# A change to a kernel

A Trainium2 kernel in raw Bass. Each change is traced through the code before it is run; then its result is given, and at the end why.

## The inputs

From the reference program:

~~~python
D_MODEL = 1024
BATCH = 1
SEQ = 512
DEPTH = 1
POOL_WINDOWS = (2, 4, 8, 16)
POOL_WIDTH = D_MODEL // 2
POOL_GROUP = POOL_WIDTH // len(POOL_WINDOWS)
HEAD_DIM = 64
N_HEADS = (D_MODEL // 2) // HEAD_DIM
N_KV_HEADS = 2
ATTN_WIDTH = N_HEADS * HEAD_DIM
KV_WIDTH = N_KV_HEADS * HEAD_DIM
WINDOW = 128
BLOCK = 128
ROPE_THETA = 500000.0
ROT_DIM = HEAD_DIM // 4
MIX_WIDTH = POOL_WIDTH + ATTN_WIDTH
IN_WIDTH = POOL_WIDTH + ATTN_WIDTH + 2 * KV_WIDTH
D_FF = 2816
EPS = 1e-6
NEG_INF = -1e30
NSA_HEADS = 8
NSA_KV_GROUPS = 2
NSA_GROUP = NSA_HEADS // NSA_KV_GROUPS
NSA_WIDTH = NSA_HEADS * HEAD_DIM
NSA_KV_WIDTH = NSA_KV_GROUPS * HEAD_DIM
CMP_BLOCK = 32
CMP_STRIDE = 16
CMP_SPAN = CMP_BLOCK // CMP_STRIDE
CMP_HIDDEN = 256
SLC_BLOCK = 64
SLC_RATIO = SLC_BLOCK // CMP_STRIDE
SLC_TOPK = 16
OVERLAP_W = (1, 2, 2, 2, 1)
WINDOW_2 = 512
WIN_QBLOCK = 128
REL_BUCKETS = 32
REL_MAX_DIST = 128
RWKV_HEADS = 8
RWKV_WIDTH = RWKV_HEADS * HEAD_DIM
LORA_W = 64
LORA_A = 64
def setup_inputs(seed=0):
    out = dict(first_inputs(seed))
    for name, value in second_inputs(seed + 1).items():
        if name != "x":
            out[name + "_2"] = value
    return out
def setup_inputs(seed=0):
    import zlib
    import numpy as np
    out = dict(_drawn_inputs(seed))
    spreads = {}
    factors = {'sinks': 6.346,
     'ffn2_post': 3.291,
     'q_norm_g_2': 8.0,
     'k_norm_g_2': 8.0,
     'cmp_pe_k_2': 8.0,
     'cmp_pe_v_2': 5.617,
     'rwkv_w2_2': 7.624,
     'rwkv_a0_2': 7.147,
     'rwkv_k_k_2': 24.587,
     'rwkv_k_a_2': 4.198,
     'rwkv_ln_g_2': 3.003,
     'rwkv_ln_b_2': 52.203,
     'conv_b_2': 8.0,
     'rel_bias_2': 7.447}
    for name, (base, spread) in spreads.items():
        noise = np.random.default_rng([zlib.crc32(name.encode()), seed]).standard_normal(out[name].shape)
        drawn = base * np.exp(spread * noise) if base else spread * noise
        out[name] = jnp.asarray(drawn.astype(out[name].dtype))
    for name, factor in factors.items():
        out[name] = (out[name] * factor).astype(out[name].dtype)
    return out
~~~

## The kernel

This version passes the check below. Parts that the changes do not touch are left out, as marked.

~~~python
import math
from contextlib import ExitStack
import concourse.bass as bass
from concourse import mybir
F32 = mybir.dt.float32
F32R = mybir.dt.float32r
I32 = mybir.dt.int32
ACT = mybir.ActivationFunctionType
ALU = mybir.AluOpType
P = 128
S = 512
D = 1024
# ... lines 13 to 15 left out
KF = FF // P
EPS = 1e-6
NH = 8
HD = 64
C = 64
NCH = S // C
KAPPA = math.exp(-0.5)
# ... lines 23 to 26 left out
RING = 4
# ... lines 28 to 32 left out
FIRST = {}
_n = 0
for _stage, _count in STREAM:
    FIRST[_stage] = _n
# ... lines 37 to 43 left out
COL = {}
_n = 0
for _name, _count in PARAMS:
    COL[_name] = _n
    _n += _count
# ... lines 49 to 55 stand in the diff
RSQRTS = (("ffn1_in", 1), ("ffn1_post", 1), ("mix_in", 1), ("pool_in", 1), ("attn_in", 1), ("wout_post", 1),
          ("ffn2_in", 1), ("ffn2_post", 1), ("nsa_in", 1), ("head", 7), ("kk", 4), ("gn", 4), ("conv_in", 1))
# ... lines 58 to 82 left out
def build(nc, x, positions, params, const, mix_const, w_pool, w_ffn1_gu, w_ffn1_down, w_in, w_out, w_ffn2_gu,
          w_ffn2_down, w_nsa, nsa_const, rel_bias, distance_code, cmp_pe, cmp_w1, cmp_w2,
          w_rwkv, rwkv_const, rwkv_w2a2, rwkv_g2, w_gates, w_merge, w_out_2, w_conv_up, w_conv_down, out):
    with ExitStack() as ctx:
        def sb(name, shape, dt=F32):
            return ctx.enter_context(nc.sbuf_tensor(name, shape, dt))
        sems = {}
        def sem(name):
            name = SHARED.get(name, (name, 0))[0]
            if name not in sems:
                sems[name] = ctx.enter_context(nc.semaphore(name))
            return sems[name]
        def nth(name, count):
            return sem(name), count + SHARED.get(name, (name, 0))[1]
# ... lines 97 to 104 stand in the diff
        x_place = ctx.enter_context(nc.sbuf_tensor("x_place", [P, KD * S], F32))
        prm = sb("prm", [P, NPARAM])
        cst = sb("cst", [P, 2, P])
# ... lines 108 to 112 left out
        sq = sb("sq", [P, 2, S])
        acc = sb("acc", [P, S])
        rstd = sb("rstd", [P, S])
        tmp = sb("tmp", [P, 2, S])
        rcs = sb("rcs", [P, 6 * C + P + C])
        level = [rcs[:, C * i:C * (i + 1)] for i in range(6)]
# ... lines 119 to 124 stand in the diff
            h_hi = scope.enter_context(nc.sbuf_tensor("h_hi", [P, KD, S], F32R))
            h_lo = scope.enter_context(nc.sbuf_tensor("h_lo", [P, KD, S], F32R))
        with ExitStack() as scope:
# ... lines 128 to 142 left out
        with ExitStack() as scope:
            def in_a(name, shape, dt=F32):
                return scope.enter_context(nc.sbuf_tensor(name, shape, dt))
# ... lines 146 to 165 left out
        with ExitStack() as scope:
            with ExitStack() as early:
                def in_e(name, shape, dt=F32):
                    return early.enter_context(nc.sbuf_tensor(name, shape, dt))
# ... lines 170 to 200 left out
        def by_tile(x):
            return x.rearrange("p (n t) -> p n t", n=NT)
# ... lines 203 to 212 left out
        def param(name, k=0):
            return prm[:, COL[name] + k:COL[name] + k + 1]
        with ExitStack() as scope:
            pin = in_a("pin", [P, 14, S])
            yl = in_a("yl", [P, 4, S])
            bonus = in_a("bonus", [P, 4, S])
            pair_sets = [rw_pair_set(in_a, "0", KK0, MOD0), odd_set]
            with ExitStack() as early:
                late_stage = early.enter_context(nc.sbuf_tensor("late_stage", [P, LATE, S], F32))
# ... lines 222 to 229 stand in the diff
        with ExitStack() as scope:
            m_hi, m_lo = in_a("m_hi", [P, KD, S], F32R), in_a("m_lo", [P, KD, S], F32R)
# ... lines 232 to 240 left out
        def _(sp):
# ... lines 242 to 244 left out
            sp.dma_start(prm[:, :], params).then_inc(sem("params_in"), 16)
            def load(c, s, source, width=CHUNK, first=False):
                if not first:
                    sp.wait_ge(*nth("w_split", c - RING + 1))
                sp.dma_start(w_raw[:, s, 0:width], source).then_inc(sem(f"w_in{s}"), 16)
            def stream(c0, n, source, first=False):
                if first:
                    for u in range(RING):
                        load(u, u, source(u), first=True)
                with sp.Fori(1 if first else 0, n // RING) as i:
                    for u in range(RING):
                        load(i * RING + (c0 + u), (c0 + u) % RING, source(i * RING + u))
                for u in range(n - n % RING, n):
                    load(c0 + u, (c0 + u) % RING, source(u))
# ... lines 259 to 297 left out
            sp.dma_start(rcs[:, :], rwkv_const[:, 2 * S:]).then_inc(sem("rwkv_small_in"), 16)
            sp.dma_start(mask4[:, :], rwkv_const[:, 0:S]).then_inc(sem("rwkv_small_in"), 16)
            sp.dma_start(reset[:, :], rwkv_const[:, S:2 * S]).then_inc(sem("rwkv_small_in"), 16)
            sp.dma_start(w2a2[:, :], rwkv_w2a2).then_inc(sem("rwkv_small_in"), 16)
# ... lines 302 to 304 left out
            for group in range(2):
                sp.wait_ge(*nth(f"fill_out{group}", 16 * sum(f // 4 % 2 == group for f in range(NFILL - LATE))))
# ... lines 307 to 333 left out
        def _(pool):
            def split(c, turn, s, width=CHUNK, first=False):
                pool.wait_ge(*nth(f"w_in{s}", (turn + 1) * 16))
                if not first:
                    pool.wait_ge(*nth("w_used", c - RING + 1))
# ... lines 339 to 341 left out
                nc.gpsimd.tensor_tensor(w_lo[:, s, 0:width], raw, w_hi[:, s, 0:width].bitcast(F32),
                                        ALU.subtract).then_inc(sem("w_split"), 1)
            def stream(c0, n, first=False):
                if first:
                    for u in range(RING):
                        split(u, 0, u, first=True)
                with pool.Fori(1 if first else 0, n // RING) as i:
                    for u in range(RING):
                        v = c0 + u
                        split(i * RING + v, i + v // RING, v % RING)
                for u in range(n - n % RING, n):
                    v = c0 + u
                    split(v, v // RING, v % RING)
# ... lines 355 to 365 left out
            stream(FIRST["w_out"], KD)
            stream(FIRST["ffn2_up"], 2 * KF)
            stream_down(FIRST["ffn2_down"])
# ... lines 369 to 375 stand in the diff
                        if k == 1:
                            pool.wait_ge(*nth("mats_ready", 2 * m + half + 1))
                        elif k >= 3:
                            pool.wait_ge(*nth("level_x", 10 * m + 2 * (k - 3) + half + 1))
                        nc.gpsimd.tensor_tensor(OT[:, k % 2, units_of(half), :]
                                                .rearrange("p (n e) t -> p n e t", e=2),
# ... lines 382 to 387 stand in the diff
                    .then_inc(sem("oA_rounded"), 1)
                pool.wait_ge(*nth("oA_rounded", m + 1))
                nc.gpsimd.tensor_tensor(o_lo[:, m, :], oA2[:, m, :], o_hi[:, m, :].bitcast(F32), ALU.subtract)\
# ... lines 391 to 400 left out
        def _(pe):
            def chunk(c, s, k0, k1, rhs_hi, rhs_lo, dst, start, stop, each=None, w0=None, also=None,
                      shift=0):
                w0 = k0 if w0 is None else w0
# ... lines 405 to 466 left out
            def attend_window(n, g, unit):
                keys = slice(max(0, n - 1) * P, (n + 1) * P)
# ... lines 469 to 598 left out
            def fill(n=1):
                for f in range(filled[0], filled[0] + n):
                    if f == NFILL - 1:
                        pe.wait_ge(*nth("fill_read", NFILL - LATE + 1))
                    elif 4 <= f <= NFILL - LATE:
                        pe.wait_ge(*nth("fill_read", f - 3 if f < 14 else f))
                    chunk(FIRST["rwkv"] + f, (FIRST["rwkv"] + f) % RING, 0, KD, h_hi, h_lo,
                          bank[fill_bank(f)][:, :], True, True).then_inc(sem("w_used"), 1)
                filled[0] += n
# ... lines 608 to 731 left out
            fill()
            for u, (n, g) in enumerate(units):
                if u + 1 < len(units):
# ... lines 735 to 761 stand in the diff
                    n = 2 * half + i
                    for j, src in enumerate((Bh, Kh)):
                        at = slice(i * 4 * C + j * 2 * C, i * 4 * C + (j + 1) * 2 * C)
                        for e, c in DIAGONALS:
                            rows, tok = half_rows(e), slice(n * P + c * C, n * P + c * C + C)
                            last = nc.tensor.matmul(bank[HALF_BANKS[half][e]][half_rows(c), at], src[rows, tok],
                                                    AR[rows, n, :, half_rows(c)], start=True, stop=True,
                                                    skip_group_check=True)
                last.then_inc(sem("rw_scores"), 1)
# ... lines 771 to 777 stand in the diff
                    if part:
                        pe.wait_ge(*nth("rw_tok", 4 * m + 1))
                    for n in range(NT):
                        last = nc.tensor.transpose(bank[6 + i % 2][:, n * P:(n + 1) * P], srcs[i][:, n, :], ident)
                    last.then_inc(sem("rw_turned"), 1)
            def rw_turn_a(m):
                AR = pair_sets[m % 2][2]
                pe.wait_ge(*nth("rw_tok", 4 * m + 2))
# ... lines 786 to 791 left out
                last.then_inc(sem("rw_turned"), 1)
            def level_start(m, half):
                pe.wait_ge(*nth("level_start", 2 * m + half + 1))
                for i in range(2):
                    n = 2 * half + i
                    for e in range(2):
                        for c in range(2):
                            rows, at = half_rows(c), slice((2 * i + e) * C, (2 * i + e) * C + C)
                            nc.tensor.matmul(bank[TURN_BANKS[half]][rows, at], DT[rows, 2 * n + e, :], eye2[rows, :],
                                             start=True, stop=True, skip_group_check=True)
                    for c, e in DIAGONALS:
                        rows = half_rows(c)
                        last = nc.tensor.matmul(bank[HALF_BANKS[half][c]][half_rows(e), i * C:i * C + C],
                                                eye2[rows, :], DT[rows, 2 * n + e, :], start=True, stop=True,
                                                skip_group_check=True)
                last.then_inc(sem("level_turned"), 1)
            def keyed_values(m):
                Vt = pair_sets[m % 2][6]
                pe.wait_ge(*nth("rw_tok", 4 * m + 3))
# ... lines 811 to 843 left out
            def level_dt(m, k, half):
# ... lines 845 to 849 left out
                for u in range(4 * half, 4 * half + 4):
                    for e in range(2):
                        rows = half_rows(e)
# ... lines 853 to 887 stand in the diff
                    pe.wait_ge(*nth("rw_tok", 4 * m + 4))
                    for i in range(2):
                        n = 2 * half + i
                        for e, c in DIAGONALS:
                            rows = half_rows(e)
                            last = nc.tensor.matmul(bank[HALF_BANKS[half][e]][half_rows(c), i * P:i * P + P],
                                                    DT[rows, 2 * n + c, :],
# ... lines 895 to 902 stand in the diff
                    tiles = [(bank[c][half_rows(e), :], bank[2 + c][half_rows(e), :], half_rows(c), half_rows(e), e,
# ... lines 904 to 919 left out
                    for qm, yn, tok, rows, e, ug in tiles:
# ... lines 921 to 928 stand in the diff
                pe.wait_ge(*nth("state", 2 * c))
# ... lines 930 to 946 left out
            pe.wait_ge(*nth("walk_read", 2 * (NCH - 1)))
# ... lines 948 to 961 left out
            def project_b(m):
                c = FIRST["merge"] + m
                chunk(c, c % RING, 4, 8, o_hi, o_lo, bank[2 * (m % 4) + 1][:, :], True, True,
                      "o_ready" if m == 0 else None, w0=0).then_inc(sem("w_used"), 1)
# ... lines 966 to 991 left out
        def _(act):
            def logs():
                nc.scalar.preload_act_table_set("natural_log_exp_and_others")
            def round_h(tag, k0, n):
                for k in range(n):
                    act.wait_ge(*nth(tag + "_h32", k + 1))
                    nc.scalar.activation(h_hi[:, k0 + k, :], tmp[:, k % 2, :], ACT.Copy).then_inc(sem(tag + "_h_hi"), 1)
            def inv_rms(tag, ready, count, n=D, b=0):
# ... lines 1000 to 1003 left out
                nc.scalar.activation(rstd[:, :], rstd[:, :], ACT.Exp, scale=-0.5).then_inc(sem(tag + "_rstd"), 1)
# ... lines 1005 to 1015 left out
            def norm_ahead(tag, gain, x_ready, b=4):
                logs()
                for k in range(KD):
# ... lines 1019 to 1023 left out
                    nc.scalar.activation(sq[:, k % 2, :], xT[:, k, :], ACT.Square).then_inc(sem(tag + "_in_sq"), 1)
                inv_rms(tag + "_in", tag + "_in_sq_used", KD, b=b)
            def ffn_up(tag):
                nc.scalar.preload_act_table(ACT.Silu)
                with act.Fori(0, KF // 2) as i:
                    for u in range(2):
                        act.wait_ge(*nth(tag + "_gate_scaled", 2 * i + u + 1))
                        nc.scalar.activation(tmp[:, u, :], tmp[:, u, :], ACT.Silu).then_inc(sem(tag + "_silu"), 1)
            def copy_out(tag, c0, per, y):
                logs()
                for m in range(KD):
# ... lines 1035 to 1037 left out
                    nc.scalar.activation(sq[:, m % 2, :], bank[4 + m % 4][:, :], ACT.Square).then_inc(sem(tag + "_sq"), 1)
# ... lines 1039 to 1085 left out
            def pool_squares(k0):
                for k in range(k0, k0 + 2):
# ... lines 1088 to 1090 left out
                    nc.scalar.activation(sq[:, k % 2, :], mixed[:, k, :], ACT.Square).then_inc(sem("pool_in_sq"), 1)
# ... lines 1092 to 1110 left out
            for m in range(KD):
# ... lines 1112 to 1114 left out
                nc.scalar.activation(sq[:, m % 2, :], mixed[:, m, :], ACT.Square).then_inc(sem("wout_sq"), 1)
# ... lines 1116 to 1129 left out
            def fill_out(n=1):
                for f in range(filled[0], filled[0] + n):
                    act.wait_ge(*nth("w_used", FIRST["rwkv"] + f + 1))
                    late = f - NFILL + LATE
                    if f == 0:
                        act.wait_ge(*nth("x_out", 16))
                    elif f >= 8 and f % 4 == 0 and late < 0:
                        act.wait_ge(*nth(f"fill_out{f // 4 % 2}", 64 * (f // 8)))
                    place = stage[:, f % 8, :] if late < 0 else late_stage[:, late, :]
                    nc.scalar.activation(place, bank[fill_bank(f)][:, :], ACT.Copy).then_inc(sem("fill_read"), 1)
                    act.wait_ge(*nth("fill_read", f + 1))
                    act.dma_start(fill_dram.ap()[:, f * S:(f + 1) * S], place)\
                        .then_inc(sem("fill_late" if late >= 0 else f"fill_out{f // 4 % 2}"), 16)
                filled[0] += n
            def head_rms(i, width=S):
# ... lines 1145 to 1147 left out
                nc.scalar.activation(tmp[:, i % 2, 0:width], bank[i % 2][:, 0:width], ACT.Ln, bias=param("eps"),
                                     scale=1.0 / HD).then_inc(sem("head_ln"), 1)
# ... lines 1150 to 1163 left out
            for v in range(2):
# ... lines 1165 to 1167 left out
                if v == 0:
# ... lines 1169 to 1172 left out
                    nc.scalar.activation(sq[:, 0, 0:2 * NCMP], kcn[:, :], ACT.Square).then_inc(sem("head_sq"), 1)
# ... lines 1174 to 1218 left out
            for u, (n, g) in enumerate(units):
                if u + 1 < len(units):
# ... lines 1221 to 1255 stand in the diff
                to = pair_sets[m % 2][3][:, :, :, 1, :] if i == 3 else \
                    pair_sets[m % 2][4 + i][:, :, :].rearrange("p n (e d) -> p n e d", e=2)
# ... lines 1258 to 1268 stand in the diff
                                         bank[TURN_BANKS[half]][:, 0:4 * C].rearrange("p (u t) -> p u t", u=4),
                                         ACT.Copy).then_inc(sem("d_ready"), 1)
                    nc.scalar.activation(by_bank(DT[:, units_of(half), :]), two_banks(HALF_BANKS[half][0], 2 * C),
                                         ACT.Copy).then_inc(sem(f"dt_ready{half}"), 1)
# ... lines 1273 to 1280 stand in the diff
                        nc.scalar.activation(by_bank(Dm[:, units_of(0), :]), two_banks(HALF_BANKS[0][0], 2 * C),
                                             ACT.Copy).then_inc(sem("d_ready"), 1)
# ... lines 1283 to 1285 left out
                                         ACT.Copy).then_inc(sem("dt_ready0"), 1)
                    if k < 5:
# ... lines 1288 to 1311 stand in the diff
                g = flat(gates[:, 4 * i:4 * i + 4, :])
                nc.scalar.activation(g, g, ACT.Sigmoid).then_inc(sem("merge_gate"), 1)
            logs()
            for m in range(4):
                act.wait_ge(*nth("gn_centred", m + 1))
                nc.scalar.activation(gn_work[m], yl[:, m, :], ACT.Square).then_inc(sem("gn_sq"), 1)
# ... lines 1318 to 1321 left out
            for m in range(4):
                act.wait_ge(*nth("gn_ln", m + 1))
                nc.scalar.activation(gn_work[m], gn_work[m], ACT.Exp, scale=-0.5).then_inc(sem("gn_rstd"), 1)
            norm_ahead("conv", "ffn_norm", "conv_x_ready")
            nc.scalar.preload_act_table(ACT.Silu)
            with act.Fori(0, KF // 2) as i:
                for u in range(2):
                    p = 2 * i + u
                    for v in range(2):
                        w, bias = (prm[:, bass.ds(p + (COL[n] + KF * v), 1)] for n in ("conv_w2", "conv_b"))
# ... lines 1332 to 1335 left out
                    nc.scalar.activation(bank[2 * u + 1][:, :], tmp[:, 1, :], ACT.Silu).then_inc(sem("conv_silu"), 1)
        @block.vector
        def _(dve):
            def pre_norm(tag, gain, ready, src=xT, k0=0, n=KD, done=0):
                dve.wait_ge(*nth(tag + "_in_rstd", 1))
                def rest(k):
                    dve.wait_ge(*nth(tag + "_h_hi", k + 1))
                    nc.vector.tensor_tensor(h_lo[:, k0 + k, :], tmp[:, k % 2, :], h_hi[:, k0 + k, :].bitcast(F32),
                                            ALU.subtract).then_inc(sem(ready), 1)
# ... lines 1345 to 1381 left out
            def sum_out(tag):
                nc.vector.memset(acc[:, :], 0.0).then_inc(sem(tag + "_acc_zero"), 1)
                dve.wait_ge(*nth(tag + "_acc_zero", 1))
                for m in range(KD):
# ... lines 1386 to 1388 left out
                    nc.vector.tensor_tensor(acc[:, :], acc[:, :], sq[:, m % 2, :], ALU.add).then_inc(sem(tag + "_acc"), 1)
            def post_norm(tag, gain, factor, y, after=None):
                dve.wait_ge(*nth(tag + "_post_rstd", 1))
                dve.wait_ge(*nth(tag + "_y_read", KD))
                for k in range(KD):
# ... lines 1394 to 1396 left out
                    nc.vector.scalar_tensor_tensor(xT[:, k, :], tmp[:, k % 2, :], factor, xT[:, k, :],
                                                   ALU.mult, ALU.add).then_inc(sem(tag + "_x_ready"), 1)
# ... lines 1399 to 1416 left out
            step = [0]
            def link(ins):
                step[0] += 1
                ins.then_inc(sem("angle_step"), 1)
                dve.wait_ge(*nth("angle_step", step[0]))
            a0, a1, a2 = (ang[:, i, :] for i in range(3))
# ... lines 1423 to 1595 left out
            def link(ins):
                chain[0] += 1
                ins.then_inc(sem("cmp_step"), 1)
                dve.wait_ge(*nth("cmp_step", chain[0]))
            for v in range(2):
# ... lines 1601 to 1607 left out
                nc.vector.tensor_tensor(t, t, x, ALU.add).then_inc(sem("gelu_arg"), 1)
# ... lines 1609 to 1643 left out
            def nsa_weights(n, g, unit):
                def link(ins):
                    wstep[0] += 1
                    ins.then_inc(sem("nsa_weight_step"), 1)
                    dve.wait_ge(*nth("nsa_weight_step", wstep[0]))
# ... lines 1649 to 1670 left out
            def link(ins):
                steps[0] += 1
                ins.then_inc(sem("rw_step"), 1)
                dve.wait_ge(*nth("rw_step", steps[0]))
            def mix(j):
                for i, (a, _) in enumerate(RW_GROUPS):
                    if j == a:
                        dve.wait_ge(*nth(f"pin_in{i}", 16))
                if j:
                    dve.wait_ge(*nth("mixed_in", j))
                c = RW_ORDER[j]
                x, d = pin[:, c, :], tmp[:, 1, :]
                nc.vector.tensor_scalar(d[:, 0:1], x[:, 0:1], -1.0, None, ALU.mult)
# ... lines 1684 to 1735 stand in the diff
                for half in range(2):
                    dve.wait_ge(*nth("rw_scores", 2 * m + half + 1))
# ... lines 1738 to 1746 left out
                    link(nc.vector.tensor_tensor(to.rearrange("p (n e) t -> p n e t", e=2),
                                                 mats[:, 2 * half:2 * half + 2, :, 0, :],
                                                 level[0].unsqueeze(1).unsqueeze(1).to_broadcast([P, 2, 2, C]),
                                                 ALU.mult))
# ... lines 1751 to 1758 stand in the diff
                        nc.vector.tensor_tensor(by_bank(X[:, units_of(half), :]), two_banks(HALF_BANKS[half][0], 2 * C),
                                                eye2.unsqueeze(1).unsqueeze(1).to_broadcast([P, 2, 2, C]), ALU.add)\
# ... lines 1761 to 1769 stand in the diff
                nc.vector.tensor_tensor(by_chunk(pin[:, m, :]), q_m[:, 0, :, :, :],
                                        AR[:, :, 1, :].rearrange("p n (c t) -> p c n t", c=2), ALU.add)
# ... lines 1772 to 1776 left out
            dve.wait_ge(*nth("rw_head_sum", 8))
            for c in range(NCH):
# ... lines 1779 to 1792 left out
                if c:
                    for e in range(2):
# ... lines 1795 to 1797 left out
                        nc.vector.tensor_tensor(y, y, bank[e][rows, 0:4 * HD].rearrange("p (m i) -> p m i", m=4),
                                                ALU.add).then_inc(sem("walk_read"), 1)
            dve.wait_ge(*nth("walk_read", 2 * (NCH - 1)))
# ... lines 1801 to 1814 left out
            for m in range(KD):
                dve.wait_ge(*nth("w_used", FIRST["merge"] + m + 1))
# ... lines 1817 to 1821 left out
                nc.vector.tensor_tensor(m_hi[:, m, :], sq[:, 0, :], sq[:, 1, :], ALU.add).then_inc(sem("gates_used"), 1)
# ... lines 1823 to 1835 left out
            def conv_pair(i):
                for u in range(2):
# ... lines 1838 to 1854 left out
                    nc.vector.tensor_tensor(hi, tmp[:, 0, :], gate, ALU.mult).then_inc(sem("conv_a32"), 1)
                    nc.vector.tensor_tensor(value, tmp[:, 0, :], gate, ALU.mult).then_inc(sem("conv_a32"), 1)
# ... lines 1857 to 1868 left out
def _layouts(inputs):
# ... lines 1870 to 1880 left out
    cols = lambda name: columns(one[name].reshape(-1))
# ... lines 1882 to 1885 left out
    values = {
# ... lines 1887 to 1889 left out
        "g_pool": cols("g_pool"), "g_attn": cols("g_attn"), "sinks": np.tile(one["sinks"], (P, 1)),
# ... lines 1891 to 1925 left out
    before, upto = s < t, s <= t
    levels = [(s >> (k + 1) == t >> (k + 1)) & ((s >> k) % 2 == 0) & ((t >> k) % 2 == 1) for k in range(6)]
    reset = np.tile(np.arange(S) % C != 0, (P, 1))
# ... lines 1929 to 1932 left out
    merge = np.concatenate([blocks(one["w_proj_a_2"]), blocks(one["w_proj_b_2"])], 2)
# ... lines 1934 to 1965 left out
~~~

## The check

Each version is built for the chip and then run in the instruction-level simulator with its race detector on. The run must end, and the outputs must be finite and agree with the reference within bounds. A version can fail by a data race, a semaphore race, a deadlock, NaN or inf, wrong values, a read of memory that it has not written, or a refusal by the build. The simulator fills memory that was never written with NaN and refuses most reads of bytes that still belong to an earlier tile. The race detector takes semaphore waits and drains, with what follows from them, as order. Queue order serves between TensorE's matmuls and transposes, except in the row-tile case below; on another engine it does not order a compute instruction's write after an earlier compute instruction's read, whatever the distance. It also counts as data races, when nothing orders them, two engines on one PSUM bank and 32-partition quadrant, reads included; two matmuls from different row tiles of one tiling mode into one bank and quadrant; and two Pool instructions in which different Q7 cores both read or both write the same 16 partitions, the cores being counted from each operand's start partition. A wait on an engine's compute instruction covers its earlier compute instructions. Most reads of SBUF or PSUM bytes last written under another tensor's name are refused, padding included.

## Change 1, to the kernel above

~~~diff
--- before.py
+++ after.py
@@ -49,7 +49,6 @@
 NPARAM = _n
 RW_ORDER = (12, 13, 0, 4, 8, 1, 5, 9, 2, 6, 10, 3, 7, 11)
 RW_GROUPS = ((0, 2), (2, 5), (5, 8), (8, 11), (11, 14))
-PREPARE_AT = {4: 1, 5: 2, 6: 4, 8: 6}
 NFILL, LATE = 14 + 2 * KD, 7
 NUNIT = 2 * NT
 NORMS = (("ffn1", KD), ("mix", KD), ("pool", 4), ("attn", 4), ("ffn2", KD), ("nsa", KD), ("conv", KD))
@@ -97,8 +96,9 @@
         with ExitStack() as scope:
             xT = scope.enter_context(nc.sbuf_tensor("xT", [P, KD, S], F32))
         with ExitStack() as scope:
-            KK0, MOD0, SG, RATE, CUM, UPTO = (scope.enter_context(nc.sbuf_tensor(n, [P, S], F32))
-                                            for n in ("KK0", "MOD0", "SG", "RATE", "CUM", "UPTO"))
+            KK0, MOD0, SG0, CUM = (scope.enter_context(nc.sbuf_tensor(n, [P, S], F32))
+                                   for n in ("KK0", "MOD0", "SG0", "CUM"))
+            decay = scope.enter_context(nc.sbuf_tensor("decay", [P, NCH, 1 + C], F32))
             UG = scope.enter_context(nc.sbuf_tensor("UG", [P, 2, 4, P], F32))
         with ExitStack() as scope:
             stage = scope.enter_context(nc.sbuf_tensor("stage", [P, 8, S], F32))
@@ -119,6 +119,7 @@
         head_ones2, eye2 = rcs[:, 6 * C:6 * C + P], rcs[:, 6 * C + P:]
         w2a2 = sb("w2a2", [P, 4 * P])
         PC = sb("PC", [P, 4, NCH])
+        keep = sb("keep", [P, 4])
         psum = ctx.enter_context(nc.psum_tensor("bank", [P, 8, S], F32))
         bank = [psum[:, i, :] for i in range(8)]
         with ExitStack() as scope:
@@ -222,8 +223,10 @@
             mats = in_a("mats", [P, NT, 2, 4, C])
             Dm, DT, X = (in_a(n, [P, 2 * NT, C]) for n in ("Dm", "DT", "X"))
             OT = in_a("OT", [P, 2, 2 * NT, C])
+            sig = in_a("sig", [P, 7, S])
         g2 = UG[:, 0, :, :].rearrange("p a b -> p (a b)")
-        PREV, INV = SG, CUM
+        SG, RATE = [SG0[:, :]] + [sig[:, m, :] for m in range(3)], [sig[:, 3 + m, :] for m in range(4)]
+        PREV, UPTO, INV = decay[:, :, 0:C], decay[:, :, 1:], CUM
         gn_work = [sq[:, 0, :], sq[:, 1, :], tmp[:, 0, :], tmp[:, 1, :]]
         mask4, reset = rstd, acc
         state = sq[:, :, 0:4 * HD].rearrange("p s (m i) -> p s m i", m=4)
@@ -369,7 +372,10 @@
             stream(FIRST["nsa"], 11)
             stream(FIRST["rwkv"], 14)
             stream(FIRST["gates"], 2 * KD)
-            stream(FIRST["merge"], RING)
+            def rate_over_decay(m):
+                pool.wait_ge(*nth("decays", 2 * (m + 1)))
+                nc.gpsimd.tensor_tensor(RATE[m], RATE[m], INV[:, :], ALU.mult).then_inc(sem("rate_over_decay"), 1)
+            rate_over_decay(0)
             for m in range(4):
                 for k in range(1, 6):
                     for half in range(2):
@@ -382,6 +388,9 @@
                                                 mats[:, 2 * half:2 * half + 2, :, 0, :],
                                                 level[k].unsqueeze(1).unsqueeze(1).to_broadcast([P, 2, 2, C]),
                                                 ALU.mult).then_inc(sem("level_mask"), 1)
+                    if k == 4 and m < 3:
+                        rate_over_decay(m + 1)
+            stream(FIRST["merge"], RING)
             pool.wait_ge(*nth("oA_in", 16))
             for m in range(4):
                 nc.gpsimd.tensor_tensor(o_hi[:, m, :], oA2[:, m, :], one[:, 0:1].to_broadcast([P, S]), ALU.mult)\
@@ -735,27 +744,29 @@
                     nsa_scores(*units[u + 1], u + 1)
                 fill()
                 nsa_weigh(n, g, u)
-            def rw_prepare(m, step):
-                cols = slice(m * P, (m + 1) * P)
-                if step == 1:
-                    pe.wait_ge(*nth("lora_in", 1))
-                    if m:
-                        pe.wait_ge(*nth("rw_tok", 4 * m))
-                    nc.tensor.matmul(bank[6][:, :], w2a2[0:64, cols], pin[0:64, 12, :], start=True, stop=True)
-                    nc.tensor.matmul(bank[7][:, :], w2a2[64:128, cols], pin[64:128, 12, :], start=True, stop=True)\
-                        .then_inc(sem("lora"), 1)
-                elif step == 3:
-                    pe.wait_ge(*nth("lora_read", m + 1))
-                    pe.wait_ge(*nth("rw_square", m + 1))
-                    nc.tensor.matmul(bank[6][:, :], head_ones2, sq[:, 0, :], start=True, stop=True)\
-                        .then_inc(sem("rw_head_sum"), 1)
-                    pe.wait_ge(*nth("rk_product", m + 1))
-                    nc.tensor.matmul(bank[7][:, :], head_ones2, sq[:, 1, :], start=True, stop=True)\
-                        .then_inc(sem("rw_head_sum"), 1)
+            def lora(m):
+                cols, b = slice(m * P, (m + 1) * P), 6 - 2 * (m % 2)
+                if m >= 2:
+                    pe.wait_ge(*nth("lora_read", m - 1))
+                nc.tensor.matmul(bank[b][:, :], w2a2[0:64, cols], pin[0:64, 12, :], start=True, stop=True)
+                nc.tensor.matmul(bank[b + 1][:, :], w2a2[64:128, cols], pin[64:128, 12, :], start=True, stop=True)\
+                    .then_inc(sem("lora"), 1)
+            def head_sums(m):
+                pe.wait_ge(*nth("rw_square", m + 1))
+                nc.tensor.matmul(bank[6][:, :], head_ones2, sq[:, 0, :], start=True, stop=True)\
+                    .then_inc(sem("rw_head_sum"), 1)
+                pe.wait_ge(*nth("rk_product", m + 1))
+                nc.tensor.matmul(bank[7][:, :], head_ones2, sq[:, 1, :], start=True, stop=True)\
+                    .then_inc(sem("rw_head_sum"), 1)
             pe.wait_ge(*nth("rwkv_small_in", 4 * 16))
-            for step in range(1, 6):
-                fill(2 if step < 3 else 1)
-                rw_prepare(0, step)
+            fill(3)
+            pe.wait_ge(*nth("lora_in", 1))
+            for m in range(4):
+                lora(m)
+            pe.wait_ge(*nth("lora_read", 4))
+            fill(1)
+            head_sums(0)
+            fill(3)
             def rw_scores(m, half):
                 Bh, Kh, AR = pair_sets[m % 2][:3]
                 for i in range(2):
@@ -771,7 +782,6 @@
             def rw_turn(m, part):
                 Bh, Kh, AR = pair_sets[m % 2][:3]
                 if part == 0:
-                    pe.wait_ge(*nth("hats", 4 * (m + 1)))
                     pe.wait_ge(*nth("bonus_done", m + 1))
                 srcs = (by_tile(Bh[:, :]), by_tile(Kh[:, :]), by_tile(pin[:, 8 + m, :]))
                 for i in ((0, 1), (2,))[part]:
@@ -853,35 +863,36 @@
                         last = nc.tensor.matmul(bank[TURN_BANKS[half]][rows, u % 4 * C:u % 4 * C + C], X[rows, u, :],
                                                 DT[rows, u, :], start=True, stop=True, skip_group_check=True)
                 last.then_inc(sem("level_dt"), 1)
-            rw_turn(0, 0)
-            rw_turn(0, 1)
             for m in range(4):
                 AtV, Bt, Kt, Vt = pair_sets[m % 2][3:]
+                pe.wait_ge(*nth("hats", 5 * (m + 1)))
                 rw_scores(m, 0)
+                rw_turn(m, 0)
                 if m:
                     pe.wait_ge(*nth("chunk_terms_read", m))
                 rw_scores(m, 1)
+                rw_turn(m, 1)
                 rw_turn_a(m)
                 if m:
                     pe.wait_ge(*nth("chunk_terms_copied", m))
                 level_start(m, 0)
-                level_start(m, 1)
+                if m < 3:
+                    pe.wait_ge(*nth("rw_tok", 4 * m + 4))
+                    head_sums(m + 1)
                 for k in range(1, 6):
                     level_x(m, k, 0)
                     if k > 1:
                         level_dt(m, k - 1, 1)
+                    else:
+                        level_start(m, 1)
                     level_x(m, k, 1)
                     if k == 1:
                         keyed_values(m)
-                        if m < 3:
-                            rw_prepare(m + 1, 1)
                     if k < 5:
                         level_d(m, k, 0)
                     level_dt(m, k, 0)
                     if k < 5:
                         level_d(m, k, 1)
-                    if m < 3:
-                        rw_prepare(m + 1, k + 1)
                 level_dt(m, 5, 1)
                 for half in range(2):
                     pe.wait_ge(*nth(f"dt_ready{half}", 6 * m + 6))
@@ -895,8 +906,6 @@
                                                     AtV[rows, n, c, :, :].rearrange("p a i -> p (a i)"), start=True,
                                                     stop=True, skip_group_check=True)
                     last.then_inc(sem("ug"), 1)
-                if m < 3:
-                    rw_turn(m + 1, 0)
                 pe.wait_ge(*nth("ug_read", 2 * m + 2))
                 for n in range(NT):
                     first, second = slice(n * C, n * C + C), slice((NT + n) * C, (NT + n) * C + C)
@@ -921,8 +930,6 @@
                         last = nc.tensor.matmul(yn[:, second], Kt[tok, n, rows], Vt[tok, n, rows], start=False,
                                                 stop=True, skip_group_check=True)
                 last.then_inc(sem("chunk_terms"), 1)
-                if m < 3:
-                    rw_turn(m + 1, 1)
             pe.wait_ge(*nth("chunk_terms_copied", 4))
             pe.wait_ge(*nth("chunk_terms_read", 4))
             for c in range(1, NCH):
@@ -1221,35 +1228,49 @@
                     nsa_exps(*units[u + 1], u + 1)
                 fill_out()
                 nsa_copies(n, g, u)
-            def rw_prepare(m, step):
-                if step == 1:
-                    act.wait_ge(*nth("lora", m + 1))
-                    nc.scalar.activation(SG[:, :], bank[6][:, :], ACT.Sigmoid, bias=param("w0", m))
-                    nc.scalar.activation(RATE[:, :], bank[7][:, :], ACT.Sigmoid, bias=param("a0", m))\
-                        .then_inc(sem("lora_read"), 1)
-                elif step == 2:
-                    act.wait_ge(*nth("kk", m + 1))
-                    if m:
-                        act.wait_ge(*nth("rw_head_sum", 2 * m))
-                    nc.scalar.activation(sq[:, 0, :], pair_sets[m % 2][0][:, :], ACT.Square).then_inc(sem("rw_square"), 1)
-                elif step == 3:
-                    act.wait_ge(*nth("cumulative", m + 1))
-                    nc.scalar.activation(UPTO[:, :], CUM[:, :], ACT.Exp, scale=-KAPPA).then_inc(sem("decays"), 1)
-                    nc.scalar.activation(PREV[:, :], PREV[:, :], ACT.Exp, scale=-KAPPA).then_inc(sem("decays"), 1)
-                    act.wait_ge(*nth("decays", 3 * m + 2))
-                    nc.scalar.activation(INV[:, :], CUM[:, :], ACT.Exp, scale=KAPPA).then_inc(sem("decays"), 1)
-                elif step == 5:
-                    act.wait_ge(*nth("kk_sum", m + 1))
-                    nc.scalar.activation(tmp[:, 0, :], tmp[:, 0, :], ACT.Ln, scale=65536.0).then_inc(sem("kk_ln"), 1)
-                    act.wait_ge(*nth("kk_ln", m + 1))
-                    nc.scalar.activation(tmp[:, 0, :], tmp[:, 0, :], ACT.Exp, bias=param("ln_256"), scale=-0.5)\
-                        .then_inc(sem("kk_rstd"), 1)
+            def sigmoids(m):
+                b = 6 - 2 * (m % 2)
+                act.wait_ge(*nth("lora", m + 1))
+                nc.scalar.activation(SG[m], bank[b][:, :], ACT.Sigmoid, bias=param("w0", m))
+                nc.scalar.activation(RATE[m], bank[b + 1][:, :], ACT.Sigmoid, bias=param("a0", m))\
+                    .then_inc(sem("lora_read"), 1)
+            def key_rates(m):
+                KK, MOD = pair_sets[m % 2][:2]
+                act.wait_ge(*nth("lora_read", m + 1))
+                act.wait_ge(*nth("keep_ready", 1))
+                nc.scalar.activation(MOD[:, :], RATE[m], ACT.Identity, bias=keep[:, m:m + 1], scale=param("k_a", m))\
+                    .then_inc(sem("key_rate"), 1)
+                act.wait_ge(*nth("mixed_in", 3 * m + 5))
+                if m:
+                    act.wait_ge(*nth("rw_head_sum", 2 * m - 1))
+                nc.scalar.activation(sq[:, 0, :], pin[:, 4 + m, :], ACT.Square, scale=param("k_k", m))\
+                    .then_inc(sem("rw_square"), 1)
+            def decays(m):
+                act.wait_ge(*nth("cumulative", m + 1))
+                nc.scalar.activation(UPTO, CUM[:, :].rearrange("p (c t) -> p c t", t=C), ACT.Exp, scale=-KAPPA)\
+                    .then_inc(sem("decays"), 1)
+                act.wait_ge(*nth("decays", 2 * m + 1))
+                nc.scalar.activation(INV[:, :], CUM[:, :], ACT.Exp, scale=KAPPA).then_inc(sem("decays"), 1)
+            def key_norm(m):
+                act.wait_ge(*nth("kk_sum", m + 1))
+                nc.scalar.activation(tmp[:, 0, :], tmp[:, 0, :], ACT.Ln, scale=65536.0).then_inc(sem("kk_ln"), 1)
+                act.wait_ge(*nth("kk_ln", m + 1))
+                nc.scalar.activation(tmp[:, 0, :], tmp[:, 0, :], ACT.Exp, bias=param("ln_256"), scale=-0.5)\
+                    .then_inc(sem("kk_rstd"), 1)
+            fill_out(2)
             act.wait_ge(*nth("mixed_in", 2))
             nc.scalar.activation(pin[:, 13, :], pin[:, 13, :], ACT.Sigmoid)
             nc.scalar.activation(pin[0:64, 12, :], pin[0:64, 12, :], ACT.Tanh).then_inc(sem("lora_in"), 1)
-            for step in range(1, 6):
-                rw_prepare(0, step)
-                fill_out((1, 1, 1, 1, 3)[step - 1])
+            fill_out(1)
+            for m in range(4):
+                sigmoids(m)
+            logs()
+            key_rates(0)
+            decays(0)
+            fill_out(1)
+            key_norm(0)
+            key_rates(1)
+            fill_out(3)
             flat = lambda x: x.rearrange("p a b -> p (a b)")
             def rw_turned(m, i):
                 act.wait_ge(*nth("rw_turned", 4 * m + i + 1))
@@ -1258,11 +1279,10 @@
                 b = bank[7 if i == 3 else 6 + i % 2][:, :].rearrange("p (n e d) -> p n e d", n=NT, e=2)
                 nc.scalar.activation(to, b, ACT.Copy).then_inc(sem("rw_tok"), 1)
             by_bank = lambda x: x.rearrange("p (n b) t -> p b n t", b=2)
-            for i in range(3):
-                rw_turned(0, i)
             for m in range(4):
                 AtV = pair_sets[m % 2][3]
-                rw_turned(m, 3)
+                for i in range(4):
+                    rw_turned(m, i)
                 for half in range(2):
                     act.wait_ge(*nth("level_turned", 2 * m + half + 1))
                     nc.scalar.activation(Dm[:, units_of(half), :],
@@ -1273,8 +1293,6 @@
                 act.wait_ge(*nth("akv", m + 1))
                 nc.scalar.activation(AtV[:, :, :, 0, :].rearrange("p n c t -> p c n t"), two_banks(2, 4 * C), ACT.Copy)\
                     .then_inc(sem("akv_read"), 1)
-                if m < 3:
-                    rw_prepare(m + 1, 1)
                 for k in range(1, 6):
                     if k < 5:
                         act.wait_ge(*nth("level_d", 8 * m + 2 * (k - 1) + 1))
@@ -1288,24 +1306,23 @@
                         act.wait_ge(*nth("level_d", 8 * m + 2 * (k - 1) + 2))
                         nc.scalar.activation(by_bank(Dm[:, units_of(1), :]), two_banks(HALF_BANKS[1][0], 2 * C),
                                              ACT.Copy).then_inc(sem("d_ready"), 1)
-                    if m < 3:
-                        rw_prepare(m + 1, k + 1)
+                    if k == 1 and m < 3:
+                        key_norm(m + 1)
+                    elif k == 2 and m < 3:
+                        decays(m + 1)
+                    elif k == 4 and m < 2:
+                        key_rates(m + 2)
                 for half in range(2):
                     act.wait_ge(*nth("ug", 2 * m + half + 1))
                     nc.scalar.activation(UG[:, half, :, :].rearrange("p (i e) t -> p e i t", e=2),
                                          psum[:, HALF_BANKS[half][0]:HALF_BANKS[half][0] + 2, 0:2 * P]
                                          .rearrange("p e (i t) -> p e i t", i=2), ACT.Copy).then_inc(sem("ug_read"), 1)
-                if m < 3:
-                    rw_turned(m + 1, 0)
-                    rw_turned(m + 1, 1)
                 act.wait_ge(*nth("chunk_terms", m + 1))
                 by_chunk = lambda x: x.rearrange("p (n c t) -> p c n t", n=NT, c=2)
                 y_n = psum[:, 2:4, :].rearrange("p c (j n t) -> p j c n t", j=2, n=NT)
                 nc.scalar.activation(by_chunk(yl[:, m, :]), y_n[:, 0, :, :, :], ACT.Copy)
                 nc.scalar.activation(by_chunk(pin[:, 8 + m, :]), y_n[:, 1, :, :, :], ACT.Copy)\
                     .then_inc(sem("chunk_terms_copied"), 1)
-                if m < 3:
-                    rw_turned(m + 1, 2)
             nc.scalar.preload_act_table(ACT.Sigmoid)
             act.wait_ge(*nth("gates_in", 16))
             for i in range(4):
@@ -1684,52 +1701,66 @@
                 link(nc.vector.tensor_tensor(d[:, 1:], x[:, 0:S - 1], x[:, 1:], ALU.subtract))
                 nc.vector.scalar_tensor_tensor(x, d, param("mu", c), x, ALU.mult, ALU.add)\
                     .then_inc(sem("mixed_in"), 1)
-            def rw_prepare(m, step):
-                r_, k_, v_ = pin[:, m, :], pin[:, 4 + m, :], pin[:, 8 + m, :]
+            def decay_sum(m):
+                dve.wait_ge(*nth("lora_read", m + 1))
+                nc.vector.tensor_tensor_scan(CUM[:, :], reset[:, :], SG[m], 0.0, ALU.mult, ALU.add)\
+                    .then_inc(sem("cumulative"), 1)
+            def keys(m):
+                MOD = pair_sets[m % 2][1]
+                dve.wait_ge(*nth("key_rate", m + 1))
+                dve.wait_ge(*nth("mixed_in", 3 * m + 5))
+                link(nc.vector.tensor_tensor(MOD[:, :], MOD[:, :], pin[:, 4 + m, :], ALU.mult))
+                nc.vector.scalar_tensor_tensor(sq[:, 1, :], pin[:, m, :], param("r_k", m), MOD[:, :], ALU.mult,
+                                               ALU.mult).then_inc(sem("rk_product"), 1)
+            def sums_out(m):
+                dve.wait_ge(*nth("rw_head_sum", 2 * m + 2))
+                nc.vector.tensor_scalar(tmp[:, 0, :], bank[6][:, :], 1e-24, None, ALU.max).then_inc(sem("kk_sum"), 1)
+                nc.vector.tensor_tensor(bonus[:, m, :], bank[7][:, :], pin[:, 8 + m, :], ALU.mult)\
+                    .then_inc(sem("bonus_done"), 1)
+            by_chunk3 = lambda x: x.rearrange("p (c t) -> p c t", t=C)
+            chunks_of = lambda x: x.rearrange("p n (c t) -> p n c t", t=C)
+            of_tiles = lambda x: x.rearrange("p (n c) t -> p n c t", c=2)
+            def decayed(m):
+                MOD, AR = pair_sets[m % 2][1:3]
+                dve.wait_ge(*nth("decays", 2 * (m + 1)))
+                nc.vector.tensor_tensor(chunks_of(AR[:, :, 1, :]), of_tiles(by_chunk3(pin[:, m, :])), of_tiles(UPTO),
+                                        ALU.mult).then_inc(sem("hats"), 1)
+                nc.vector.tensor_tensor(MOD[:, :], MOD[:, :], INV[:, :], ALU.mult).then_inc(sem("hats"), 1)
+            def removal(m):
                 KK, MOD, AR = pair_sets[m % 2][:3]
-                if step == 1:
-                    dve.wait_ge(*nth("mixed_in", 3 * m + 5))
-                    nc.vector.tensor_scalar(KK[:, :], k_, param("k_k", m), None, ALU.mult).then_inc(sem("kk"), 1)
-                elif step == 2:
-                    dve.wait_ge(*nth("lora_read", m + 1))
-                    link(nc.vector.tensor_tensor_scan(CUM[:, :], reset[:, :], SG[:, :], 0.0, ALU.mult, ALU.add))
-                    nc.vector.tensor_tensor(PREV[:, :], CUM[:, :], SG[:, :], ALU.subtract)\
-                        .then_inc(sem("cumulative"), 1)
-                    link(nc.vector.tensor_scalar(MOD[:, :], RATE[:, :], 1.0, param("k_a", m), ALU.subtract,
-                                                 ALU.mult))
-                    link(nc.vector.scalar_tensor_tensor(MOD[:, :], MOD[:, :], 1.0, k_, ALU.add, ALU.mult))
-                    nc.vector.scalar_tensor_tensor(sq[:, 1, :], r_, param("r_k", m), MOD[:, :], ALU.mult, ALU.mult)\
-                        .then_inc(sem("rk_product"), 1)
-                elif step == 4:
-                    dve.wait_ge(*nth("rw_head_sum", 2 * m + 2))
-                    nc.vector.tensor_scalar(tmp[:, 0, :], bank[6][:, :], 1e-24, None, ALU.max)\
-                        .then_inc(sem("kk_sum"), 1)
-                    nc.vector.tensor_tensor(bonus[:, m, :], bank[7][:, :], v_, ALU.mult)\
-                        .then_inc(sem("bonus_done"), 1)
-                elif step == 6:
-                    dve.wait_ge(*nth("decays", 3 * (m + 1)))
-                    dve.wait_ge(*nth("kk_rstd", m + 1))
-                    link(nc.vector.tensor_tensor(KK[:, :], KK[:, :], tmp[:, 0, :], ALU.mult))
-                    link(nc.vector.scalar_tensor_tensor(AR[:, :, 0, :], by_tile(KK[:, :]), -1.0, by_tile(PREV[:, :]),
-                                                        ALU.mult, ALU.mult))
-                    nc.vector.tensor_tensor(AR[:, :, 1, :], by_tile(r_), by_tile(UPTO[:, :]), ALU.mult)\
-                        .then_inc(sem("hats"), 1)
-                    link(nc.vector.tensor_tensor(KK[:, :], KK[:, :], RATE[:, :], ALU.mult))
-                    nc.vector.tensor_tensor(KK[:, :], KK[:, :], INV[:, :], ALU.mult).then_inc(sem("hats"), 1)
-                    nc.vector.tensor_tensor(MOD[:, :], MOD[:, :], INV[:, :], ALU.mult).then_inc(sem("hats"), 1)
-                    nc.vector.tensor_copy(PC[:, m, :], UPTO[:, C - 1::C]).then_inc(sem("hats"), 1)
-                    dve.wait_ge(*nth("hats", 4 * (m + 1)))
+                dve.wait_ge(*nth("kk_rstd", m + 1))
+                dve.wait_ge(*nth("decays", 2 * (m + 1)))
+                link(nc.vector.scalar_tensor_tensor(KK[:, :], pin[:, 4 + m, :], param("k_k", m), tmp[:, 0, :], ALU.mult,
+                                                    ALU.mult))
+                nc.vector.scalar_tensor_tensor(chunks_of(AR[:, :, 0, :]), of_tiles(by_chunk3(KK[:, :])), -1.0,
+                                               of_tiles(PREV), ALU.mult, ALU.mult).then_inc(sem("hats"), 1)
+            def replacement(m):
+                KK = pair_sets[m % 2][0]
+                dve.wait_ge(*nth("rate_over_decay", m + 1))
+                nc.vector.tensor_tensor(KK[:, :], KK[:, :], RATE[m], ALU.mult).then_inc(sem("hats"), 1)
+                nc.vector.tensor_copy(PC[:, m, :], decay[:, :, C]).then_inc(sem("hats"), 1)
+                dve.wait_ge(*nth("hats", 5 * (m + 1)))
             def level_dt_out(m, k):
                 dve.wait_ge(*nth("level_dt", 10 * m + 2 * k))
                 nc.vector.tensor_copy(DT[:, units_of(1), :],
                                       bank[TURN_BANKS[1]][:, 0:4 * C].rearrange("p (u t) -> p u t", u=4))\
                     .then_inc(sem("dt_ready1"), 1)
-            for j in range(14):
+            nc.vector.memset(decay[:, :, 0:1], 1.0)
+            nc.vector.tensor_scalar(keep[:, :], prm[:, COL["k_a"]:COL["k_a"] + 4], -1.0, 1.0, ALU.mult, ALU.add)\
+                .then_inc(sem("keep_ready"), 1)
+            for j in range(5):
                 mix(j)
-                if j in PREPARE_AT:
-                    rw_prepare(0, PREPARE_AT[j])
+            decay_sum(0)
+            keys(0)
+            mix(5)
+            decayed(0)
+            mix(6)
+            sums_out(0)
+            mix(7)
+            removal(0)
+            keys(1)
+            replacement(0)
             by_bank = lambda x: x.rearrange("p (n b) t -> p b n t", b=2)
-            dve.wait_ge(*nth("mixed_in", 14))
             dve.wait_ge(*nth("fill_late", 16 * LATE))
             for m in range(4):
                 AR = pair_sets[m % 2][2]
@@ -1751,8 +1782,6 @@
                     nc.vector.tensor_tensor(DT[:, units_of(half), :], to,
                                             eye2.unsqueeze(1).to_broadcast([P, 4, C]), ALU.add)\
                         .then_inc(sem("level_start"), 1)
-                if m < 3:
-                    rw_prepare(m + 1, 1)
                 for k in range(1, 6):
                     for half in range(2):
                         dve.wait_ge(*nth("level_x", 10 * m + 2 * (k - 1) + half + 1))
@@ -1761,9 +1790,15 @@
                             .then_inc(sem("level_x_read"), 1)
                         if half == 0 and k > 1:
                             level_dt_out(m, k - 1)
-                    if m < 3:
-                        rw_prepare(m + 1, k + 1)
+                    if m < 2 and k < 4:
+                        mix(7 + 3 * m + k)
+                    if m < 3 and k < 5:
+                        (sums_out, decay_sum, decayed, removal)[k - 1](m + 1)
                 level_dt_out(m, 5)
+                if m < 3:
+                    replacement(m + 1)
+                if m < 2:
+                    keys(m + 2)
                 dve.wait_ge(*nth("chunk_terms", m + 1))
                 by_chunk = lambda x: x.rearrange("p (n c t) -> p c n t", n=NT, c=2)
                 q_m = psum[:, 0:2, :].rearrange("p c (j n t) -> p j c n t", j=2, n=NT)
~~~

### Trace

**Step 1, hunks in order.**
- Constants: PREPARE_AT goes.
- Scope at the base of x_place: six [P,S] tensors become KK0, MOD0, SG0, CUM plus `decay` [P,8,65]; UG moves down.
- `keep` [P,4] is new.
- `sig` [P,7,S] follows OT; SG and RATE become lists, PREV and UPTO become views of `decay`.
- Pool: `rate_over_decay(m)`, and the merge stream goes after the level masks.
- PE: `lora` in banks 6/7 and 4/5, `head_sums` in 6/7, fills 3+1+3; turns move into the loop; `level_start(m, 1)` and the `rw_tok` wait move.
- ACT: `sigmoids`, `key_rates`, `decays`, `key_norm`; fill_out 2+1+1+3; turned copies move.
- DVE: `decay_sum`, `keys`, `sums_out`, `decayed`, `removal`, `replacement`; a `decay` memset and `keep`; mixes 8 to 13 move into the loop.

**Step 2, hats and decays counts.** `decayed` raises hats by 2, `removal` by 1, `replacement` by 2: 5 per m, matching `5 * (m + 1)` on PE and DVE. `decays` raises its semaphore by 2 per m, matching `2 * (m + 1)` in `decayed`, `removal` and Pool. Both counts agree.

**Step 3, does Pool overwrite RATE[m] before ACT reads it?** Pool multiplies RATE[m] in place after decays 2(m+1). On ACT, `key_rates(0)` precedes `decays(0)`; `key_rates(1)` precedes the loop and `decays(1)` is at m=0, k=2; `key_rates(2)` is at m=0, k=4 and `decays(2)` at m=1, k=2. A wait on an ACT activation covers the earlier ones, so the read is always done.

**Step 4, reuse of CUM and UPTO.** `decay_sum(1)` at m=0, k=2 overwrites CUM, whose readers as INV were Pool's `rate_over_decay(0)` and DVE's MOD product. `replacement(0)` waits `rate_over_decay` 1, then hats 5. Both readers are finished. ACT then writes UPTO for m=1 only after `cumulative` 2, which comes after that same hats wait, so the PC copy and the PREV read of m=0 are finished too. For m=2 the order repeats through `replacement(1)` at the end of m=0.

**Step 5, sq and tmp.** `keys(1)` writes sq[:,1,:] after `sums_out(0)` waited rw_head_sum 2. ACT's square for m=1 writes sq[:,0,:] after rw_head_sum 1, the sum over that half. `mix` uses tmp[:,1,:] while `key_norm` uses tmp[:,0,:]. These close on the quoted waits.

**Step 6, lora banks.** `lora(2)` rewrites 6/7 after lora_read 1, `lora(3)` rewrites 4/5 after lora_read 2. PE waits lora_read 4 before the next fill. Whether late fills 23 to 25 sit in banks 4 or 5 depends on `fill_bank`, which is left out; nothing is concluded there.

**Step 7, the memset's address.** The scopes of xT, of KK0 and its group, and of `stage` all open and close before x_place is allocated, so they share one base. KK0 starts at 0, MOD0 at 2048, SG0 at 4096, CUM at 6144, `decay` at 8192. `stage` has eight slots of 2048 bytes, so slot 4 is bytes 8192 to 10239. `decay[:, c, 0]` is at 8192 + 260c, so c = 0 to 7 reaches byte 10012 and its word. All eight words lie in slot 4 of `stage`. The question is whether slot 4 is free when `nc.vector.memset(decay[:, :, 0:1], 1.0)` is issued.

**Step 8, who uses slot 4.** NFILL is 14 + 16 = 30, LATE is 7, so fills 0 to 22 go to `stage[:, f % 8, :]`. Slot 4 serves f = 4, 12 and 20. ACT's fill_out after the unit loop totals 2+1+1+3 = 7, the late ones, so f=22 falls at u=7 and f=20 at u=5. Each `fill_out` copies the bank to its slot and then starts `act.dma_start(fill_dram...)`, which reads the slot and raises fill_out1 for f=20.

**Step 9, who waits for that DMA.** ACT waits a fill_out semaphore only where `f >= 8 and f % 4 == 0 and late < 0`. At f=20 it waits fill_out1 at 64 * 2 = 128, which is f = 4 to 7 and 12 to 15. No later staged fill takes that branch, and late ones never do. On fill_out1 the DMA of f=20 is therefore awaited only by SP: `sp.wait_ge(*nth(f"fill_out{group}", ...))`, with group 1 holding 11 fills, 176. An ACT compute instruction that follows the dma_start says nothing by itself about the DMA's completion; the Trainium skill's "DMA: Bandwidth & Descriptors" makes only the full semaphore count mean that the transfer is done.

**Step 10, can DVE have learnt of it?** SP's ordering reaches DVE through the pin loads, and those are awaited in `mix(j)`: `dve.wait_ge(*nth(f"pin_in{i}", 16))`. The first such wait is inside `mix(0)`. The memset stands before `for j in range(5): mix(j)`, with no wait of its own. The rwkv_small_in loads are issued before SP's fill_out waits, so even a wait on them would not cover it. What DVE took from the window units comes from ACT and PE, neither of which waited for f=20's DMA on any printed line. DVE lines 1649 to 1670 are left out, but no printed path goes from SP's later position to DVE that early.

In the old code the first DVE write to this overlay was KK0 at j=4, after pin_in0 and pin_in1. The new write was placed ahead of them. This is a write to SBUF against a DMA read that nothing orders: a data race, on every schedule as the detector sees it, even if the DMA has in practice finished.

**Step 11, remaining places.** The memset's value reaches PREV in `removal`, after many `link` waits, so same-engine order is sound. `keep` has its own storage and `keep_ready` guards ACT. Late_stage takes 14336 bytes; mats (8192) and Dm, DT, X (6144) fill that exactly, so with OT ahead of it `sig` lies beyond late_stage if that scope base is shared. The total SBUF sum cannot be formed. `rw_turn(m, 0)` sits after hats and bonus_done, and head_sums(m+1) after rw_tok 4m+4, so banks 6 and 7 change hands under waits.

**Step 12, weighing.** Counts and buffer reuse through the loop hold. The hoisted `decay` memset overlaps the staged slot 4 whose outgoing DMA for f=20 is awaited only by SP, and DVE meets SP's order later, in `mix(0)`. The memset is the first new DVE instruction, so it should be met before the unresolved fill banks matter. The forecast is a data race reported on those bytes.

Verdict before the run: it fails with a data race (chance of passing: 12 in 100).

### Result

The version failed with a data race.

~~~text
RaceCondition: Single-core race (core 0)
WRITE(decay) without proper synchronization with prior op READ(stage) that updates fill_out1 to 144, but this WRITE only waited on fill_out1 >= 128. The prior op is SDMA packets on HWDGE queue of Activation (qActDynamicHW) engines 0,1,2,3,4,5,6,7,8,9,10,11,12,13,14,15 (#25 on engine 0).
Prior Instruction I-10484 : ACT DMACopy wait:S[fill_read]>=21 out=[dt.float32@rwkv_and_gates_set+10240:[[15360, 128], [1, 512]]] in=[dt.float32@stage_set+2048:[[4096, 128], [1, 512]]] queue=qActDynamicHW mode=Copy oob_is_err=True cce_op=AluOpType.bypass single_packet=False ant_dge_precooked=True  update:S[fill_out1]+=16
Current Instruction I-12178 : DVE Memset wait:S[rwkv_small_in]>=64 out=[dt.float32@decay_set:[[520, 128], [65, 8]]] mode=Const constant=1065353216 
~~~

## Trying a fix

Steps 7 to 10 found it. I-10484, with fill_read>=21, is f=20's DMA reading `stage` slot 4; it raises fill_out1 from 128 to 144. The `decay` memset, I-12178, overwrites eight words there with no fill_out1 order beyond 128. It must follow the pin_in waits inside `mix`.

~~~diff
--- before.py
+++ after.py
@@ -1746,9 +1746,9 @@
                                       bank[TURN_BANKS[1]][:, 0:4 * C].rearrange("p (u t) -> p u t", u=4))\
                     .then_inc(sem("dt_ready1"), 1)
-            nc.vector.memset(decay[:, :, 0:1], 1.0)
             nc.vector.tensor_scalar(keep[:, :], prm[:, COL["k_a"]:COL["k_a"] + 4], -1.0, 1.0, ALU.mult, ALU.add)\
                 .then_inc(sem("keep_ready"), 1)
             for j in range(5):
                 mix(j)
+            nc.vector.memset(decay[:, :, 0:1], 1.0)
             decay_sum(0)
             keys(0)
~~~

After `mix(4)` DVE has waited for pin_in0 and pin_in1, whose loads likely follow SP's wait for fill_out1 at 176, so slot 4 is free. The link in `keys(0)` covers the memset before `removal(0)` reads PREV. `keep` stays early for ACT, and no count or space changes. The risk is a second fault that the first hid: the place of `sig` over older tensors, or the left-out bank choices. Chance of passing: 74 in 100.

The patched version failed with a data race.

~~~text
RaceCondition: Single-core race (core 0)
WRITE(MOD1) without proper synchronization with prior op READ(h_hi) which is PE instruction #5342, but this WRITE is only synchronized with PE instructions through #5336.
Prior Instruction I-6126 :  PE Matmult out=[dt.float32@bank_set+2560:[[4096, 128], [1, 512]]] in=[dt.float32r@h_hi_set+512:[[4096, 128], [1, 512]], dt.float32r@w_lo_set+128:[[4096, 128], [1, 128]]] start_tensor_calc=False stop_tensor_calc=False tile_size=(128, 128) tile_position=(0, 0) 
Current Instruction I-10647 : ACT Activation wait:S[keep_ready]>=1 out=[dt.float32@MOD1_set:[[512, 128], [1, 512]]] in=[dt.float32@sig_set+2048:[[3584, 128], [1, 512]], dt.float32@keep_set+1:[[4, 128], [1, 1]], dt.float32@prm_set+118:[[311, 128], [1, 1]], 0] func=ActivationFunctionType.Identity  update:S[key_rate]++1
~~~

### A second try, on top of the first

The first fault is gone; another that it hid now shows. I-10647 on ACT is `key_rates(1)`: keep column 1, `sig` slot 4 = RATE[1]. It writes MOD1, which overlays `h_hi`. `key_norm(0)` gave ACT PE's order only through `head_sums(0)`, likely #5336. #5342, into bank 5 (2560/512), likely belongs to f=27 of PE's last `fill(3)`, which still reads `h_hi`. Before the change the odd set was first written inside the m loop, behind fill_late; the change put `key_rates(1)` before `fill_out(3)`. The write must follow f=29. `fill_out(3)` waits for w_used of f=27 to 29, so the call belongs after it. That also orders DVE's MOD1 write in `keys(1)`, through key_rate 2. No printed write to KK1 or the rest of the odd set comes before fill_late.

~~~diff
--- before.py
+++ after.py
@@ -1270,6 +1270,6 @@
             fill_out(1)
             key_norm(0)
+            fill_out(3)
             key_rates(1)
-            fill_out(3)
             flat = lambda x: x.rearrange("p a b -> p (a b)")
             def rw_turned(m, i):
~~~

Waiting for f=29's w_used covers every earlier matmul on PE, so nothing reads `h_hi` or `h_lo` when MOD1 is written. PE's last fills and ACT's copies need nothing from `keys(1)`, so no cycle arises, and key_rate and rw_square keep their counts. Earlier writes to `sig` and `decay` passed the detector on the way. What remains is the m loop, not yet shown clean: the left-out TURN_BANKS and the reordered turns. Chance of passing: 77 in 100.

The patched version passed the check.

The pass bears out the two moves together. The first move alone was run, and the detector then stopped at the second fault; the second move was not run without the first. The patched version was not run on a chip. The faults are cured by orders already in the program. Given up is that `key_rates(1)` may run beside PE's last fills; on ACT it now comes after the last three copies instead of before them. The places of the pin loads, and f=27 as the reader, were guessed at left-out lines. No printed place still calls for mending.

## Why change 1 failed

The rule that decides the first fault, from the Trainium skill's "DMA: Bandwidth & Descriptors", is that only the full semaphore count shows that a DMA has finished. Before the change, DVE first wrote this overlay at j=4, behind pin_in0 and pin_in1.

The runs showed a second fault with a rule of its own. A wait on an engine's compute instruction covers that instruction and its earlier compute instructions, not those issued after it. The waits in front of `key_rates(1)` reach PE no later than the sums of `head_sums(0)`, and PE's `fill(3)` comes after them. Before the change, the odd set was protected by `dve.wait_ge(*nth("fill_late", 16 * LATE))`, which stands before the m loop.

A chip is exposed too. Nothing holds the memset back from a DMA still reading the slot, which could store 1.0 words for fill 20. Nothing holds the MOD1 write back from matmuls still streaming `h_hi`, which could take key rates for activations (neither was run on a chip).

The trace in hindsight. The forecast of a data race was right, and by the real cause of the first message. Steps 7 to 10 decided it: the overlay address, the slot of f=20, the wait of 128 and the missing path to DVE. Recounted, eleven fills in group 1 give 176, and the last word starts at 8192 + 260 × 7 = 10012.

The trace missed the second fault. It followed `key_rates(1)` through its read of RATE[1] in step 3 and its square in step 5, but never asked which older tensor lies under MOD1. Step 12's statement that buffer reuse through the loop holds is wider than the steps behind it.

One more order was missing in the failing version: `hats` 5 there did not make PE wait for ACT's last `fill_out(3)` before `rw_scores(0, 0)`. In the patched version it does, through `keys(1)` and key_rate 2. Whether those banks meet depends on `fill_bank` and `HALF_BANKS`, which are left out, and neither message concerns them.

Step 6 rested on the left-out `fill_bank`, and step 10 on left-out DVE lines and the unseen place of the pin loads. The first result settles the DVE doubt, and the pass clears the bank doubt of step 6 as far as the simulator goes.

To carry over. When a write is hoisted ahead of its old place, find which earlier buffer shares its bytes, and whether some order, direct or through another engine's waits, still puts the write after every reader of that buffer. For a DMA that order can start from its full count; for matmuls, from the last one that reads the buffer or from a later PE compute instruction.
